# A change to a kernel

A Trainium2 kernel in raw Bass. Each change is traced through the code before it is run; then its result is given, and at the end why.

## The inputs

From the reference program:

~~~python
D_MODEL = 1024
BATCH = 1
SEQ = 512
DEPTH = 1
HEAD_DIM = 128
MIX_WIDTH = D_MODEL
GDN_WIDTH = MIX_WIDTH // 2
RET_WIDTH = MIX_WIDTH - GDN_WIDTH
GDN_HEADS = GDN_WIDTH // HEAD_DIM
RET_HEADS = RET_WIDTH // HEAD_DIM
SHORT_CONV = 4
FFN_CONV = 3
D_FF = ((8 * D_MODEL // 3 + 255) // 256) * 256
CHUNK = 64
RET_ROPE_BASE = 10000.0
EPS = 1e-6
IN_SPLITS = (GDN_WIDTH, GDN_WIDTH, GDN_WIDTH, GDN_WIDTH, GDN_HEADS, GDN_HEADS,
             RET_WIDTH, RET_WIDTH, RET_WIDTH, RET_WIDTH)
IN_COLS = 4 * GDN_WIDTH + 2 * GDN_HEADS + 4 * RET_WIDTH
DEPTH_2 = 2
N_MIXERS = 3
HEAD_DIM_2 = 64
BLOCK = 128
D_FF_2 = 4 * D_MODEL
A_HEADS = D_MODEL // HEAD_DIM_2
A_GROUPS = ((128, 1, 6), (512, 4, 5), (2048, 16, 5))
B_HEADS = D_MODEL // (2 * HEAD_DIM_2)
C_HEADS = D_MODEL // HEAD_DIM_2
C_KV_HEADS = 4
C_GROUP = C_HEADS // C_KV_HEADS
GRID_W = 64
ROPE_THETA = 10000.0
AXIS_ROPE_DIM = HEAD_DIM_2 // 2
NUM_BUCKETS = 32
REL_MAX_DISTANCE = 1024
REL_BIAS_HEADS = A_HEADS
def setup_inputs(seed=0):
    out = dict(first_inputs(seed))
    for name, value in second_inputs(seed + 1).items():
        if name != "x":
            out[name + "_2"] = value
    return out
def setup_inputs(seed=0):
    import zlib
    import numpy as np
    out = dict(_drawn_inputs(seed))
    spreads = {}
    factors = {'gdn_norm_w': 5.841,
     'mlp_norm_w': 3.957,
     'norm_mix_g_2': 4.802,
     'norm_final_g_2': 8.258,
     'b_lambda_2': 5.019,
     'b_subln_g_2': 45.772,
     'norm_mlp_g_2': 3.367}
    for name, (base, spread) in spreads.items():
        noise = np.random.default_rng([zlib.crc32(name.encode()), seed]).standard_normal(out[name].shape)
        drawn = base * np.exp(spread * noise) if base else spread * noise
        out[name] = __import__('jax').numpy.asarray(drawn.astype(out[name].dtype))
    for name, factor in factors.items():
        out[name] = (out[name] * factor).astype(out[name].dtype)
    return out
~~~

## The kernel

This version passes the check below. Parts that the changes do not touch are left out, as marked.

~~~python
import math
from contextlib import ExitStack
import numpy as np
import concourse.bass as bass
from concourse import mybir
F32 = mybir.dt.float32
F32R = mybir.dt.float32r
ALU = mybir.AluOpType
ACT = mybir.ActivationFunctionType
AX_X = mybir.AxisListType.X
P = 128
SEQ = 512
D = 1024
KD = D // P
TOK = SEQ // P
EPS = 1e-6
# ... lines 17 to 28 left out
B_SLOTS = 4
# ... lines 30 to 35 left out
    half = BUCKETS // 2
# ... lines 37 to 81 left out
        at, n = CONST_AT[name]
# ... lines 83 to 147 left out
        self.kt, self.upg, self.cols, self.step, self.iters = kt, upg, cols, step, iters
        self.per = len(cols) * upg
        self.u0, self.g0 = Projection.units, Projection.groups
        Projection.units += self.per * iters
        Projection.groups += len(cols) * iters
        self.norm = False
def build(nc, t, out):
# ... lines 155 to 158 left out
    def sb(name, shape, dt=F32):
        return ctx.enter_context(nc.sbuf_tensor(name, shape, dt))
    def region(*specs):
        with ExitStack() as own:
            return [own.enter_context(nc.sbuf_tensor(n, s, d)) for n, s, d in specs]
    with ctx:
        hT = sb("hT", [P, KD, SEQ])
        raw = sb("raw", [P, 2, UNIT])
        w_hi = sb("w_hi", [P, 2, UNIT], F32R)
        w_lo = sb("w_lo", [P, 2, UNIT], F32R)
# ... lines 169 to 174 stand in the diff
        both_w = sb("both_w", [P, KD])
# ... lines 176 to 181 stand in the diff
            return v
        ident, upper, ones = const("ident"), const("upper"), const("ones")
        mean_head, mean_model = const("mean_head"), const("mean_model")
        eps = const("eps")
        def par_col(name, n=0):
            return par[:, PAR_AT[name] + n:PAR_AT[name] + n + 1]
        def tiles_of(v):
            return [v[:, k, :] for k in range(v.shape[1])]
        _, x_rows = region(("x_behind", [P, KD, SEQ], F32), ("x_rows", [P, TOK, D], F32))
# ... lines 191 to 196 stand in the diff
        g_m, g_dT = (hT[:, 4 * i:4 * i + 4, :].rearrange("p c (h d) -> p c h d", h=4) for i in range(2))
        _, ab_raw, ab_both, one_hot, rel_bias, bias_rows = region(
# ... lines 199 to 201 left out
        _, a_q, a_k, a_near, a_vb, a_stage, a_pT = region(
# ... lines 203 to 211 left out
        weighted_sq = a_stage[:, 0, :]
# ... lines 213 to 216 left out
        _, b_parts = region(("parts_behind", [P, 2 * KD, SEQ], F32), ("b_parts", [P, 4, B_SLOTS, SEQ], F32R))
# ... lines 218 to 242 left out
        z_four, z_tok, z_top = a_stat[:, 0:64], a_stat[:, 64:88].rearrange("p (x c g) -> p x c g", x=2, g=3), a_stat[:, 88:92]
# ... lines 244 to 253 left out
        r_model, r_head = r_cols[:, 0:TOK], r_cols[:, TOK:TOK + 8 * TOK]
        sq4 = scratch[:, 4:8, :]
# ... lines 256 to 258 left out
        ab_rows = bias_rows[0:16, 2 * SEQ:3 * SEQ]
        bank = [ctx.enter_context(nc.psum_tensor(f"bank{i}", [P, SEQ], F32)) for i in range(8)]
        proj_bank = bank[0:4]
        consts_loaded, rest_loaded = sem("consts_loaded"), sem("rest_loaded")
# ... lines 263 to 270 left out
        h_ready = sem("h_ready")
        norm_sq, norm_six, norm_two, norm_r, norm_hi, norm_lo = (
            sem(n) for n in ("norm_sq", "norm_six", "norm_two", "norm_r", "norm_hi", "norm_lo"))
# ... lines 274 to 278 left out
        def at(name):
            if name not in stages:
                stages[name] = sem(name)
            return stages[name]
# ... lines 283 to 287 left out
        p_ret = [Projection(w_in, KD, 1, (8 + 2 * n, 9 + 2 * n), 2, 1) for n in range(4)]
# ... lines 289 to 296 left out
        p_qkvs, p_o, p_in, p_dn = [], [], [], []
# ... lines 298 to 382 left out
        B_TILES = [(u, tile) for u, (kind, r) in enumerate(UNIT_KINDS[1]) if kind < 2 for tile in range(2)]
        LEVEL_BESIDE = {1: [("qk", 0)], 2: [("kt", 1)], 3: [("kt", 2)], 5: [("vt", 2)], 6: [("vt", 3)]}
# ... lines 385 to 391 stand in the diff
        ring += [("l2", n) for n in range(8)]
        ring += [("gram", c) for c in range(TOK)] + [("vt", 0), ("vt", 1)]
        ring += [("A0", c) for c in range(TOK)] + [("kt", 0)]
        for n in range(1, LEVELS):
            ring += [("P", n, 0), ("P", n, 1)] + ([("T", n - 1, 2), ("T", n - 1, 3)] if n > 1 else []) + [("P", n, 2), ("P", n, 3)]
            ring += LEVEL_BESIDE.get(n, []) + [("Z", n, c) for c in range(TOK)] + ([BEHIND_LEVEL[n]] if n in BEHIND_LEVEL else [])
            if n < LEVELS - 1:
                ring += [("T", n, 0), ("T", n, 1)]
        for c in range(TOK):
            ring += ([("ks", c)] if c else []) + AFTER_KS.get(c, []) + [("rs", c, 1), ("u", c), ("rs", c, 0)]
            ring += ([("ds", c)] if c < TOK - 1 else []) + [("rs", c, 2), ("rs", c, 3), ("o", c)]
# ... lines 403 to 409 stand in the diff
            ring += [("pv", a_last(A_VALUES[step]))] if step in A_VALUES and a_last(A_VALUES[step]) is not None else []
            ring += [("av",) + A_STAGED[step]] if step in A_STAGED else []
            ring += [("z_tok",)] if step in A_GROUPS else []
            ring += [("zb", 0), ("zb", 1)] if step in A_SPREAD else []
        ring += [("pt", 10, e) for e in range(2)] + [("zb", 2), ("av", 3, 1), ("pv", 6), ("pv", 7)]
        ring += norm_ring(4)
        ring += norm_ring(5)
        for step in range(B_STEPS):
            ring += [("bs", B_SCORES[step], j) for j in range(2)] if step in B_SCORES else []
            ring += [("at", B_TURNED[step])] if step in B_TURNED else []
            ring += [("bo", B_VALUES[step][0])] if step in B_VALUES and B_VALUES[step][1][-1] == TOK - 1 else []
            ring += [("bv", B_STAGED[step], tile) for tile in range(2)] if step in B_STAGED else []
            ring += [("brms", 0)] if B_SUMS.get(step) == 3 else []
            ring += [("brms_b", h) for h in B_ROWS.get(step, ())]
        ring += [("at", 27), ("bv", 3, 0), ("bv", 3, 1), ("bs", 30, 0), ("bs", 30, 1), ("at", 28), ("bs", 31, 0), ("bs", 31, 1)]
        ring += [("bo", 6), ("at", 29), ("brms", 1), ("at", 30), ("at", 31)] + [("brms_b", h) for h in B_HEADS[1]]
        ring += [("bo", 7), ("brms", 2)] + [("brms_b", h) for h in B_HEADS[2]]
# ... lines 427 to 434 stand in the diff
        BANKS.update({("y", 4 * half + c): ((4, 5, 6, 7), (1, 2, 3, 4))[half][c:c + 1] for half in range(2) for c in range(TOK)})
        BANKS.update({name: tuple(range(8)) for name in MIXER_RING})
# ... lines 437 to 441 left out
        for n, key in enumerate(ring):
# ... lines 443 to 448 left out
        def ring_group(pe, key):
            b, free, before = ring_slot(key)
            if before:
                pe.wait_ge(free, before)
            return b
        def ring_filled(ins):
            ins.then_inc(ring_ready, 1)
        def ring_read(eng, key):
            b, free, before = ring_slot(key)
            eng.wait_ge(ring_ready, ring_at[key] + 1)
            return b
        def ring_done(eng, ins, key):
            b, free, before = ring_slot(key)
            ins.then_inc(free, 1)
            eng.wait_ge(free, before + 1)
        def ring_taken(eng, key):
            b, free, before = ring_slot(key)
            eng.wait_ge(free, before + 1)
# ... lines 467 to 480 left out
        def own_act(act, ins):
            own(act, ins, a_own)
        def own_dve(dve, ins):
            own(dve, ins, d_own)
        def values_summed(eng, n):
            tile = a_last(n)
            if tile is None:
# ... lines 488 to 491 left out
            eng.wait_ge(bank_free, ph.g0 + n + 3)
        PARTS = ((0, 4), (4, 6), (6, 8))
# ... lines 494 to 499 stand in the diff
            ins.then_inc(what, 1)
            eng.wait_ge(what, value)
        SMALL = {n: g_small[:, i, :] for i, n in enumerate(
            ("z", "e", "l", "g", "beta", "gcum", "glast", "eg", "egl", "cd", "neg_gcum", "neg_beta_eg"))}
        a_log_b, dt_b = (par[:, PAR_AT[n]:PAR_AT[n] + GDN_HEADS] for n in ("a_log", "dt"))
        ab = g_small[:, 12:14, :].rearrange("p a (c e) -> p (a c) e", e=8)
# ... lines 506 to 509 left out
        def over(v, n):
            return v.unsqueeze(1).broadcast_to([v.shape[0], n, v.shape[1]])
# ... lines 512 to 520 left out
        def weight_loads(sp, ph):
            def round_(it, first):
                for j in range(1 if first else 0, ph.per):
                    g, q = divmod(j, ph.upg)
                    if not first or j >= 2:
                        sp.wait_ge(lo_ready, it * ph.per + ph.u0 + j - 1)
# ... lines 527 to 545 left out
        def input_part(eng, i):
            tiles = slice(*PARTS_IN[i])
            eng.dma_start(hT[:, tiles, :], t["x_tiles"][:, tiles, :]).then_inc(x_loaded[i], 16)
# ... lines 549 to 553 left out
        def _(sp):
# ... lines 555 to 567 left out
        def mixer_pool(pool):
# ... lines 569 to 572 left out
                done(pool, pool.tensor_tensor(sq4[:, n % 4, :], proj[:, n, :], proj[:, n, :], ALU.mult), at("l2_sq"), n + 1)
            for half in range(2):
                group_left(pool, p_ret[half], 1)
                pool.wait_ge(at("l2_scaled"), 4 * half + 4)
                for row in range(2):
                    pool.dma_start(turned[row::2, 4 * half:4 * half + 4, :], proj[1 - row::2, 16 + 4 * half:20 + 4 * half, :]).then_inc(
                        at("pairs_turned%d" % half), 16)
            pool.wait_ge(w_used, p_ret[3].u0 + 2)
# ... lines 581 to 587 left out
            pool.dma_start(hT[:, 4:8, :], t["x_tiles"][:, 4:8, :]).then_inc(at("x_loaded_again"), 16)
            pool.wait_ge(ring_ready, ring_at[("ro", RET_HEADS - 1)] + 1)
            pool.dma_start(hT[:, 0:4, :], t["x_tiles"][:, 0:4, :]).then_inc(at("x_loaded_again"), 16)
# ... lines 591 to 593 left out
        def norm_pool(pool, n):
            two, i = scratch[:, 0:2, :], ADDED[n]
            pool.wait_ge(norm_sq, 3 * NORM[n] + 1)
            done(pool, pool.tensor_tensor(two, two, scratch[:, 2:4, :], ALU.add), at("norm_four"), i + 1)
            pool.wait_ge(norm_sq, 3 * NORM[n] + 2)
            done(pool, pool.tensor_tensor(two, two, scratch[:, 4:6, :], ALU.add), at("norm_pairs"), i + 1)
            pool.tensor_tensor(scratch[:, 0, :], scratch[:, 0, :], scratch[:, 1, :], ALU.add).then_inc(norm_six, 1)
# ... lines 601 to 626 left out
        def _(pool):
# ... lines 628 to 651 left out
        def project(pe, ph, hi, lo, tiles_ready=None, norm=None, pairs_ready=None, order=range(KD), between=None, begun=0):
            def three(j, g, tile, k, src, start, final):
                return products(proj_bank[2 * g + tile], j, tile, k, hi[src], lo[src], start, final)
            def round_(it, by_tile):
                for g in range(2):
                    pe.wait_ge(bank_free, it * 2 + ph.g0 + g + 1)
                    for q in range(ph.upg):
# ... lines 659 to 665 left out
                        else:
                            pe.wait_ge(lo_ready, it * ph.per + ph.u0 + j + 1)
# ... lines 668 to 687 left out
                        else:
                            for tile in range(2):
                                for k in range(ph.kt):
                                    src = q * ph.kt + k
                                    if second and (tile, k) == (0, 4):
                                        pe.wait_ge(lo_ready, 2)
# ... lines 694 to 702 stand in the diff
                            norm_sums(pe, norm)
                    if between and g == 0:
                        between()
# ... lines 706 to 711 left out
            elif ph.iters > begin:
                with pe.Fori(begin, ph.iters) as it:
# ... lines 714 to 738 stand in the diff
            b = ring_group(pe, key)
            for k, n in enumerate(tiles):
                ins = one_head_sums(pe, b, k, squares(n), ready, n, weight)
            ring_filled(ins)
        def one_head_sums(pe, b, k, square, ready, n, weight):
            pe.wait_ge(ready, n + 1)
# ... lines 745 to 747 left out
        def four_transposes(pe, key, src):
            b = ring_group(pe, key)
# ... lines 750 to 752 left out
        def four_products(pe, key, lhsT, rhs):
# ... lines 754 to 756 left out
            ring_filled(ins)
        def decay_rows(pe):
            b = ring_group(pe, ("gc",))
# ... lines 760 to 762 left out
            ring_filled(nc.tensor.matmul(b[:, 16:32], ones, SMALL["g"], start=True, stop=True))
            for c in range(2):
                four_products(pe, ("R", c), lambda h: col("g", c, h).broadcast_to([P, P]), lambda h: upper)
            ring_taken(pe, ("gc",))
            for c in range(2, TOK):
                four_transposes(pe, ("R", c), lambda h: col("gcum", c, h).broadcast_to([P, P]))
# ... lines 769 to 776 stand in the diff
                for half in HALVES:
                    ins = nc.tensor.matmul(b[half, h * cols:(h + 1) * cols], lhsT(h, half), rhs(h, half), start=True, stop=True)
            ring_filled(ins)
        def side_turned(pe, key, src, halves):
            b = ring_group(pe, key)
# ... lines 782 to 784 left out
            ring_filled(ins)
        def crossed_products(pe, name, n, two, parts, cols, lhsT, rhs):
            b = [ring_group(pe, (name, n, 2 * two + k)) for k in range(2)]
# ... lines 788 to 957 left out
        def output(pe, ph, unit, k, hi, lo, ready):
            if k == 0:
                pe.wait_ge(bank_free, ph.g0 + unit + 1)
                pe.wait_ge(lo_ready, ph.u0 + unit + 1)
            pe.wait_ge(ready[0], ready[1] + k + 1)
# ... lines 963 to 985 left out
        def layer_a_tensor(pe):
            ph = p_qkvs[0]
            for step in range(A_STEPS):
                u, tile, k = step // (2 * KD), step // KD % 2, step % KD
                attention_a_parts(pe, step)
                if step % (2 * KD) == 0:
                    pe.wait_ge(lo_ready, ph.u0 + u + 1)
# ... lines 993 to 998 left out
                elif k == 0:
                    if u <= 2:
                        pe.wait_ge(bank_free, ph.g0 + u + 1)
                    elif tile == 0:
                        pe.wait_ge(at("a_tile0"), u)
                    else:
                        pe.wait_ge(bank_free, ph.g0 + u + 2)
                ins = products(proj_bank[2 * (u == 1) + tile], u, tile, k, N_HI[k], N_LO[k], k == 0, k == KD - 1)
# ... lines 1007 to 1015 stand in the diff
            for unit, k in A_OUT:
                if (unit, k) == (0, 1):
                    values_staged(pe, 3, 1)
                elif (unit, k) == (1, 0):
                    ring_taken(pe, ("av", 3, 0))
                    ring_taken(pe, ("av", 3, 1))
# ... lines 1022 to 1024 left out
                elif (unit, k) == (0, 3):
                    weighted_values(pe, 10)
            project(pe, p_o[0], ATT_HI, ATT_LO, begun=1)
        def attention_a_parts(pe, step):
            if step in A_SCORES:
# ... lines 1030 to 1032 left out
                if second:
                    pe.wait_ge(bank_free, p_qkvs[0].g0 + u + 3)
# ... lines 1035 to 1065 left out
        def values_staged(pe, r, part):
            if part == 0:
                pe.wait_ge(*((at("a_tile0"), 12) if r == 3 else (bank_free, p_qkvs[0].g0 + (2, 5, 10)[r] + 3)))
# ... lines 1069 to 1092 left out
        def layer_b_tensor(pe):
            ph = p_qkv
            for step in range(B_STEPS):
                u, tile, k = step // (2 * KD), step // KD % 2, step % KD
                attention_b_parts(pe, step)
                if step % (2 * KD) == 0:
                    pe.wait_ge(lo_ready, ph.u0 + u + 1)
# ... lines 1100 to 1105 left out
                elif k == 0:
                    if u <= 2:
                        pe.wait_ge(bank_free, ph.g0 + u + 1)
                    elif tile == 0:
                        pe.wait_ge(at("b_tile0"), u)
                    else:
                        pe.wait_ge(bank_free, ph.g0 + u + 2)
                ins = products(proj_bank[2 * (u == 1) + tile], u, tile, k, N_HI[k], N_LO[k], k == 0, k == KD - 1)
                if k == KD - 1:
# ... lines 1115 to 1122 stand in the diff
            output_b(pe, 0, 0)
            block_scores(pe, 30)
            output_b(pe, 0, 1)
# ... lines 1126 to 1151 left out
        def output_b(pe, unit, k):
            ph = p_o[1]
            if k == 0:
                pe.wait_ge(lo_ready, ph.u0 + unit + 1)
                if unit:
                    for tile in range(2):
                        ring_taken(pe, ("bv", 3, tile))
# ... lines 1159 to 1166 left out
                four_transposes(pe, ("bv", r, tile), lambda i: b_stage[:, tile, i * P:(i + 1) * P])
# ... lines 1168 to 1218 left out
        def _(pe):
# ... lines 1220 to 1256 left out
            def rows_of_output(n):
                half, c = divmod(n, TOK)
                pe.wait_ge(h_ready, KD + 4 * half + 4)
# ... lines 1260 to 1262 left out
            pe.wait_ge(norm_two, ADDED[7] + 1)
# ... lines 1264 to 1266 left out
            pe.wait_ge(norm_sq, 3 * NORM[7] + 4)
# ... lines 1268 to 1273 left out
        def split_hi(act, v0, s, it=0, per=0):
            act.wait_ge(w_loaded[s], it * (8 * per) + 16 * (v0 // 2 + 1))
            if v0 >= 2:
                act.wait_ge(w_used, it * per + v0 - 1)
            act.activation(w_hi[:, s, :], raw[:, s, :], ACT.Copy).then_inc(hi_ready, 1)
            act.wait_ge(hi_ready, it * per + v0 + 1)
        def split_lo(dve, v0, s, it=0, per=0):
            dve.wait_ge(hi_ready, it * per + v0 + 1)
            dve.tensor_tensor(w_lo[:, s, :], raw[:, s, :], w_hi[:, s, :].bitcast(F32), ALU.subtract).then_inc(lo_ready, 1)
# ... lines 1283 to 1332 left out
        def group_tile(eng, ph, it, g, tile):
            if tile == 0:
                eng.wait_ge(tile0_ready, it * 2 + ph.g0 + g + 1)
            else:
                eng.wait_ge(w_used, it * ph.per + ph.u0 + (g + 1) * ph.upg)
# ... lines 1338 to 1343 left out
        def next_split(eng, n, split, j):
            ph = residual_from[n]
            split(eng, ph.u0 + ph.iters * ph.per + j, j)
# ... lines 1347 to 1354 left out
        def norm_scalar(act, n):
            ph = residual_from.get(n)
            if ph:
                own_splits(act, ph, split_hi)
            if n == 0:
                first_inputs_scalar(act)
            for part, (a, b) in enumerate(PARTS) if n else ():
                if part == 1:
                    next_split(act, n, split_hi, 0)
                residual_part(act, n, part)
                if n in SPLIT:
                    for f in range(a, b):
                        done(act, act.activation(n_hi[:, f, :], hT[:, f, :], ACT.Copy, scale=input_weight(n, f)),
                             norm_hi, KD * SPLIT[n] + f + 1)
# ... lines 1369 to 1384 stand in the diff
                done(act, act.activation(n_hi[:, f, :], hT[:, f, :], ACT.Copy, scale=input_weight(0, f)), norm_hi, f + 1)
            for i, (f, end) in enumerate(PARTS_IN):
# ... lines 1387 to 1390 left out
                if i == 3:
                    act.dma_start(consts[:, 0:FIRST_CONSTS], t["consts"][:, 0:FIRST_CONSTS]).then_inc(consts_loaded, 16)
# ... lines 1393 to 1422 left out
        def last_norm_vector(dve):
# ... lines 1424 to 1432 left out
            for f in (6, 7):
# ... lines 1434 to 1440 left out
                if f == 6:
                    dve.wait_ge(norm_six, ADDED[7] + 1)
                    dve.wait_ge(norm_sq, 3 * NORM[7] + 3)
                    done(dve, dve.tensor_tensor(scratch[:, 0, :], scratch[:, 0, :], scratch[:, 6, :], ALU.add), norm_two, ADDED[7] + 1)
            b = ring_read(dve, ("norm", 7))
            ring_done(dve, dve.tensor_reduce(r_model, b[:, 0:2 * TOK].rearrange("p (x c) -> p c x", x=2), AX_X, ALU.add), ("norm", 7))
# ... lines 1447 to 1453 left out
        def norm_vector(dve, n):
# ... lines 1455 to 1466 left out
            else:
# ... lines 1468 to 1470 left out
                done(dve, dve.tensor_tensor(two, two, scratch[:, 2:4, :], ALU.add), at("norm_four"), 1)
                dve.wait_ge(norm_sq, 2)
                done(dve, dve.tensor_tensor(two, two, scratch[:, 4:6, :], ALU.add), at("norm_pairs"), 1)
                done(dve, dve.tensor_tensor(scratch[:, 0, :], scratch[:, 0, :], scratch[:, 1, :], ALU.add), norm_six, 1)
            if n == 2:
                weighted_squares(dve, 0, 5)
                next_split(dve, n, split_lo, 1)
                two_sums_vector(dve)
                split_lo(dve, p_qkvs[0].u0 + 2, 0)
                two_norms_vector(dve)
                return
            dve.wait_ge(norm_sq, 3 * NORM[n] + 3)
# ... lines 1483 to 1497 stand in the diff
                if f == 0:
                    ins = dve.tensor_scalar(weighted_sq, scratch[:, f, :], two_sums[:, f:f + 1], None, ALU.mult)
                else:
                    ins = dve.scalar_tensor_tensor(weighted_sq, scratch[:, f, :], two_sums[:, f:f + 1], weighted_sq, ALU.mult, ALU.add)
                own_dve(dve, ins)
        def two_sums_vector(dve):
            weighted_squares(dve, 5, KD)
            two = scratch[:, 0:2, :]
# ... lines 1506 to 1529 stand in the diff
        def conv_gates_scalar(act):
            wide = lambda a, b: proj[:, a:b, :]
            act.wait_ge(at("conv_done"), 6)
            for a, b, name in ((0, 8, "silu_qk"), (8, 12, "silu_v")):
                done(act, act.activation(wide(a, b), wide(a, b), ACT.Silu), at(name), 1)
        def gates_scalar(act):
            S = SMALL
            act.wait_ge(at("z_ready"), 1)
            own_act(act, act.activation(S["e"], S["z"], ACT.Abs))
            own_act(act, act.activation(S["e"], S["e"], ACT.Exp, scale=-1.0))
            done(act, act.activation(S["l"], S["e"], ACT.Ln, bias=ones[:, 0:1]), at("ln_ready"), 1)
            done(act, act.activation(a_log_b, a_log_b, ACT.Exp), at("ealog_ready"), 1)
            done(act, act.activation(by_head(S["beta"]), ab[:, :, 4:8], ACT.Exp, scale=-1.0), at("exp_b"), 1)
        def decays_scalar(act):
            S = SMALL
            ring_taken(act, ("gc",))
            done(act, act.activation(S["eg"], S["gcum"], ACT.Exp), at("eg_ready"), 1)
            done(act, act.activation(S["cd"], S["glast"], ACT.Exp), at("cd_ready"), 1)
            for c in range(TOK):
                b = ring_read(act, ("R", c))
                done(act, act.activation(g_eR[:, c], quad(b), ACT.Exp), at("eR_ready"), c + 1)
            act.wait_ge(at("egl_diff"), 1)
            done(act, act.activation(S["egl"], S["egl"], ACT.Exp), at("egl_ready"), 1)
            for c in range(TOK):
                ring_taken(act, ("R", c))
                for h in range(4):
# ... lines 1556 to 1561 stand in the diff
            for n in range(4 * half, 4 * half + 4):
                b = ring_read(act, ("l2", n))
                ring_done(act, act.activation(r_length[:, n, :], b[:, :], ACT.Ln, bias=eps), ("l2", n))
            four = r_length[:, 4 * half:4 * half + 4, :]
            done(act, act.activation(four, four, ACT.Exp, scale=-0.5), at("l2_r"), half + 1)
        def head_roots(act, key, n):
            b = ring_read(act, key)
            ring_done(act, act.activation(r_head[:, 4 * n:4 * n + 16], b[:, 0:16], ACT.Sqrt, bias=eps), key)
        def silu_gates(act, ph, tile, k):
            group_left(act, ph, 1)
            gates = proj[:, tile:tile + 4, :]
# ... lines 1573 to 1743 left out
        def layer_b_scalar(act):
# ... lines 1745 to 1748 left out
            def high(h):
                ring_taken(act, ("brms_b", h))
                if h == 0:
                    act.wait_ge(ring_ready, ring_at["bs", 23, 1] + 1)
# ... lines 1753 to 1769 left out
                    b = ring_read(act, ("bv", r, tile))
                    ring_done(act, act.activation(b_v[:, 2 * r + tile], quad(b), ACT.Copy), ("bv", r, tile))
# ... lines 1772 to 1776 left out
            def square(h):
                if h == 4:
                    act.wait_ge(w_used, ph.u0 + 12)
# ... lines 1780 to 1787 left out
            def block_taken(n):
                h, i = divmod(n, 4)
                b = ring_read(act, ("at", n))
                if h >= 2:
                    act.wait_ge(ring_ready, ring_at[("bo", h - 2)] + 1)
# ... lines 1793 to 1835 left out
        def _(act):
# ... lines 1837 to 1842 left out
            done(act, act.activation(ab_hi, ab_raw[:, :, :], ACT.Copy), at("ab_hi"), 1)
            def conv_last_tap(it, g):
                for tile in range(2):
# ... lines 1846 to 1851 left out
                    done(act, act.activation(proj[:, bass.ds(it * 4 + n, 1), :], taken[:, n, :].unsqueeze(1), ACT.Copy, scale=w),
                         at("conv_y"), it * 4 + n + 1)
# ... lines 1854 to 1860 stand in the diff
            silu_gates(act, p_gate, 12, 1)
            rounds(act, p_ret[2], a_own, 0, split_hi, no_group)
            rounds(act, p_ret[3], a_own, 0, split_hi, no_group, leave=True)
            mixer_scalar(act)
            rounds(act, p_out, a_own, 0, split_hi, no_group)
            norm_scalar(act, 1)
            act.wait_ge(at("ffn_taps_loaded"), 16)
            for half in range(2):
                ffn_scalar(act, half)
                rounds(act, p_down[half], a_own, 0, split_hi, no_group)
# ... lines 1871 to 1880 left out
            act.wait_ge(norm_r, NORM[7] + 1)
# ... lines 1882 to 1884 left out
        def ffn_vector(dve, half):
# ... lines 1886 to 1895 left out
            def group(it, g):
                for tile in range(2):
                    n = 2 * g + tile
                    dve.wait_ge(ff_y, it * 4 + 4 * r0 + n + 1)
                    for back in (1, 2):
# ... lines 1901 to 1903 left out
                        if back == 1 or tile == 0:
                            own_dve(dve, ins)
                done(dve, ins, at("convolved"), it * 2 + 2 * r0 + g + 1)
                if g == 1:
# ... lines 1908 to 1911 left out
                    for tile in range(2):
                        dve.wait_ge(ff_hi_ready, it * 2 + 2 * r0 + tile + 1)
                        done(dve, dve.tensor_tensor(ff_lo[:, bass.ds(it * 2 + tile, 1), :], scratch[:, tile:tile + 1, :],
                                                    ff_hi[:, bass.ds(it * 2 + tile, 1), :].bitcast(F32), ALU.subtract),
                             ff_lo_ready, it * 2 + 2 * r0 + tile + 2)
# ... lines 1917 to 1927 stand in the diff
            dve.wait_ge(at("ln_ready"), 1)
            own_dve(dve, dve.scalar_tensor_tensor(S["l"], S["z"], 0.0, S["l"], ALU.max, ALU.add))
# ... lines 1930 to 1933 left out
            own_dve(dve, dve.tensor_scalar(S["beta"], S["beta"], 1.0, None, ALU.add))
            own_dve(dve, dve.reciprocal(S["beta"], S["beta"]))
# ... lines 1936 to 2075 left out
        def copies(dve, ph, tile0, between=None, leave=False, after=None):
            def group(it, g):
                for tile in range(2):
                    b = group_tile(dve, ph, it, g, tile)
                    n = 2 * g + tile
                    ins = dve.tensor_tensor(proj[:, bass.ds(it * 4 + tile0 + n, 1), :], b[:, :].unsqueeze(1), rstd[:, :].unsqueeze(1), ALU.mult)
                    if tile == 0:
                        own_dve(dve, ins)
                free_group(dve, ins, ph, it, g)
                if after and g == 1:
                    after()
            rounds(dve, ph, d_own, 2, split_lo, no_group, group, between, leave)
# ... lines 2088 to 2114 left out
        def layer_a_vector(dve):
            ph = p_qkvs[0]
            def taken_tile(u, tile):
# ... lines 2118 to 2120 left out
                else:
                    dve.wait_ge(w_used, ph.u0 + u + 1)
# ... lines 2123 to 2143 left out
            def scores(n):
# ... lines 2145 to 2154 left out
                for e, (group, hh) in enumerate(a_heads(n)):
                    b = ring_read(dve, ("s", n, e))
                    for k, i in enumerate(tiles):
                        if group == 0:
                            bias = a_near[:, hh, 0 if i == 0 else 2 if i == TOK - 1 else 1, :]
                        else:
                            bias = (a_cls, a_far)[group - 1][:, hh, :]
# ... lines 2162 to 2199 left out
                ring_done(dve, dve.tensor_tensor(four, b[:, 0:64].rearrange("p (e i) -> p e i", i=TOK), over(fold_mask[:, 0:4], 16), ALU.mult), ("z_tok",))
# ... lines 2201 to 2268 left out
        def layer_b_vector(dve):
            ph = p_qkv
            sums, neg_lam, sub = b_small[:, 40:42], b_small[:, 42:43], b_small[:, 43:44]
            def taken_tile(u, tile):
# ... lines 2273 to 2275 left out
                else:
                    dve.wait_ge(w_used, ph.u0 + u + 1)
                if kind == 2 and r and tile == 0:
                    dve.wait_ge(ring_ready, ring_at[("bv", r - 1, 1)] + 1)
                src, roots = proj_bank[2 * (u == 1) + tile][:, :], rstd[:, :]
                if kind < 2 and r >= 2:
                    dve.wait_ge(ring_ready, ring_at["bs", 4 * (2 * r + tile - B_SLOTS) + 3, 1] + 1)
# ... lines 2283 to 2386 left out
        def _(dve):
# ... lines 2388 to 2417 left out
            def bias_taken(n):
                b, (c0, c1) = ring_read(dve, ("bias", n)), RB_PARTS[n]
                ring_done(dve, dve.tensor_copy(bias_rows[:, c0:c1], b[0:HEADS, 0:c1 - c0]), ("bias", n))
            bias_taken(0)
            bias_taken(1)
            def gates():
                gate_inputs(dve)
                bias_taken(2)
                bias_taken(3)
# ... lines 2427 to 2433 stand in the diff
            rotated(dve, 0)
            copies(dve, p_ret[2], 24, lambda: grams_vector(dve))
            rotated(dve, 1)
            first_inverse(dve)
            copies(dve, p_ret[3], 28, lambda: [values_beta(dve, c) for c in range(2)], leave=True)
# ... lines 2439 to 2477 left out
~~~

## The check

Each version is built for the chip and then run in the instruction-level simulator with its race detector on. The run must end, and the outputs must be finite and agree with the reference within bounds. A version can fail by a data race, a semaphore race, a deadlock, NaN or inf, wrong values, a read of memory that it has not written, or a refusal by the build. The simulator fills memory that was never written with NaN and refuses most reads of bytes that still belong to an earlier tile. The race detector takes semaphore waits and drains, with what follows from them, as order. Queue order serves between TensorE's matmuls and transposes, except in the row-tile case below; on another engine it does not order a compute instruction's write after an earlier compute instruction's read, whatever the distance. It also counts as data races, when nothing orders them, two engines on one PSUM bank and 32-partition quadrant, reads included; two matmuls from different row tiles of one tiling mode into one bank and quadrant; and two Pool instructions in which different Q7 cores both read or both write the same 16 partitions, the cores being counted from each operand's start partition. A wait on an engine's compute instruction covers its earlier compute instructions. Most reads of SBUF or PSUM bytes last written under another tensor's name are refused, padding included.

## Change 1, to the kernel above

~~~diff
--- before.py
+++ after.py
@@ -169,6 +169,7 @@
         consts = sb("consts", [P, CONST_COLS])
         par = sb("par", [P, PAR_N])
         ffn_w = sb("ffn_w", [P, FFN_CONV_ROWS])
+        (scratch_r,) = region(("scratch_r", [P, KD, SEQ], F32R))
         scratch = sb("scratch", [P, KD, SEQ])
         rstd = sb("rstd", [P, SEQ])
         r_cols = sb("r_cols", [P, TOK + 8 * TOK])
@@ -176,6 +177,7 @@
         two_sums = sb("two_sums", [P, KD])
         b_mark = sb("b_mark", [P, 2])
         act_mark = sb("act_mark", [P, 1])
+        ones_r = sb("ones_r", [P, P], F32R)
         def const(name, shape=None):
             at, n = CONST_AT[name]
             v = consts[:, at:at + n]
@@ -191,6 +193,7 @@
         (h_w,) = region(("h_w", [P, KD, SEQ], F32))
         n_hi, n_lo, ff_hi, ff_lo = region(("n_hi", [P, KD, SEQ], F32R), ("n_lo", [P, KD, SEQ], F32R),
                                           ("ff_hi", [P, KD * 2, SEQ], F32R), ("ff_lo", [P, KD * 2, SEQ], F32R))
+        _, length_hi = region(("length_behind", [P, 4 * KD + 8, SEQ], F32), ("length_hi", [P, KD, SEQ], F32R))
         g_A, g_kd, g_X, g_rp, proj, g_u, g_S, g_small = region(
             ("g_A", [P, TOK, 4, P], F32), ("g_kd", [P, TOK, 4, P], F32), ("g_X", [P, TOK, 4, P], F32), ("g_rp", [P, TOK, SEQ], F32),
             ("proj", [P, 32, SEQ], F32), ("g_u", [P, 4, P], F32), ("g_S", [P, 4, P], F32), ("g_small", [P, 14, 16], F32))
@@ -385,7 +388,7 @@
         BEHIND_LEVEL = {2: ("qk", 1), 3: ("qk", 2), 4: ("qk", 3)}
         AFTER_KS = {1: [("rv", c) for c in range(TOK)], 2: [("ro", 0)], 3: [("ro", 1)]}
         def norm_ring(n):
-            return [("norm", n), ("norm_b", n)]
+            return [("norm", n)]
         ring = []
         ring += norm_ring(0) + [("ab",), ("bias", 0), ("bias", 1), ("ab_turned",), ("bias", 2), ("bias", 3), ("gc",)]
         ring += [("R", c) for c in range(TOK)]
@@ -403,7 +406,7 @@
         ring += [("ro", 2), ("ro", 3), ("rms", 0)] + [("rms_b", n) for n in range(4)] + [("rms", 1)]
         ring += [("rms_b", n) for n in range(4, 8)]
         ring += norm_ring(1)
-        ring += [("norm", 2), ("norm_b", 2), ("norm_b", 3)]
+        ring += [("norm", 2), ("norm", 3)]
         for step in range(A_STEPS):
             ring += [("s", A_SCORES[step], e) for e in range(2)] if step in A_SCORES else []
             ring += [("pt", A_TURNED[step], e) for e in range(2)] if step in A_TURNED else []
@@ -427,8 +430,8 @@
         ring += norm_ring(6)
         ring += [("y", 0), ("norm", 7)] + [("y", n) for n in (4, 1, 5, 2, 6, 3, 7)]
         BANKS = {"s": (4, 5), "pt": (6, 7), "pv": (2,), ("pv", 6): (6,), ("pv", 7): (7,), "av": (3,), ("av", 0, 1): (2,), ("av", 1, 1): (2,), ("av", 2, 1): (2,), ("av", 3, 1): (2,),
-                 "z_tok": (4,), ("zb", 0): (4,), ("zb", 1): (5,), ("zb", 2): (4,), ("norm", 2): (4,), ("norm_b", 2): (7,),
-                 ("norm_b", 3): (5,), "bs": (4, 5), "at": (6,), "bo": (7,), ("bo", 7): (5,), "bv": (2, 3),
+                 "z_tok": (4,), ("zb", 0): (4,), ("zb", 1): (5,), ("zb", 2): (4,), ("norm", 2): (4,), ("norm", 3): (5,),
+                 "bs": (4, 5), "at": (6,), "bo": (7,), ("bo", 7): (5,), "bv": (2, 3),
                  "brms_b": (2, 3), ("brms", 0): (2, 3), ("brms", 1): (7,), ("brms", 2): (6,), ("norm", 7): (0,)}
         BANKS.update({("brms_b", n): (4, 5) for n in B_HEADS[1]})
         BANKS.update({("brms_b", n): (4, 7) for n in B_HEADS[2]})
@@ -494,6 +497,17 @@
         NORM = {n: i for i, n in enumerate((0, 1, 2, 4, 5, 6, 7))}
         ADDED = {n: i for i, n in enumerate((0, 1, 4, 5, 6, 7))}
         SPLIT = {0: 0, 1: 1, 2: 2, 4: 3, 5: 4, 6: 5}
+        SUMMED = {n: i for i, n in enumerate((0, 1, 2, 3, 4, 5, 6))}
+        def sum_parts(n):
+            if n == 3:
+                return scratch_r[:, 6, :], scratch_r[:, 7, :]
+            return scratch_r[:, 4, :], scratch_r[:, 5, :]
+        def sum_high(act, n, square_sum):
+            done(act, act.activation(sum_parts(n)[0], square_sum, ACT.Copy), at("sum_hi"), SUMMED[n] + 1)
+        def sum_low(dve, n, square_sum):
+            hi, lo = sum_parts(n)
+            dve.wait_ge(at("sum_hi"), SUMMED[n] + 1)
+            done(dve, dve.tensor_tensor(lo, square_sum, hi.bitcast(F32), ALU.subtract), at("sum_lo"), SUMMED[n] + 1)
         def residual_part(eng, n, part):
             group_left(eng, residual_from[n], part + 1)
         def done(eng, ins, what, value):
@@ -694,9 +708,7 @@
                                     ins = three(j, g, tile, k, src, src == 0, src == at_last)
                                     if tile == 0 and src == at_last:
                                         ins.then_inc(tile0_ready, 1)
-                                    if by_tile and norm is not None and (tile, k) == ((0, 1) if norm else (1, 0)):
-                                        norm_spread(pe, norm)
-                                    elif by_tile and norm == 0 and (tile, k) == (0, 7):
+                                    if by_tile and norm == 0 and (tile, k) == (0, 7):
                                         norm_sums(pe, 0)
                         ins.then_inc(w_used, 1)
                         if by_tile and j == 0 and norm:
@@ -714,25 +726,10 @@
                     round_(it, False)
         def norm_sums(pe, n):
             b = ring_group(pe, ("norm", n))
-            if n == 0:
-                pe.wait_ge(consts_loaded, 16)
-            pe.wait_ge(norm_two, ADDED[n] + 1)
-            for c in range(TOK):
-                ins = nc.tensor.matmul(b[:, c:c + 1], scratch[:, 0, c * P:(c + 1) * P], mean_model[:, 0:1], start=True, stop=True)
-            ring_filled(ins)
-        def norm_spread(pe, n):
-            pe.wait_ge(norm_r, NORM[n] + 1)
-            spread(pe, ("norm_b", n), r_model, 0)
-            if n == 2:
-                spread(pe, ("norm_b", 3), r_head, 0)
-        def two_sums_of(pe):
-            b = ring_group(pe, ("norm", 2))
-            pe.wait_ge(at("two_summed"), 1)
-            for c in range(TOK):
-                nc.tensor.matmul(b[:, c:c + 1], scratch[:, 0, c * P:(c + 1) * P], mean_model[:, 0:1], start=True, stop=True)
-                ins = nc.tensor.matmul(b[:, TOK + c:TOK + c + 1], weighted_sq[:, c * P:(c + 1) * P], mean_model[:, 0:1],
-                                       start=True, stop=True)
-            ring_filled(ins)
+            pe.wait_ge(at("sum_lo"), SUMMED[n] + 1)
+            hi, lo = sum_parts(n)
+            nc.tensor.matmul(b[:, :], ones_r[:, :], hi, start=True, stop=False)
+            ring_filled(nc.tensor.matmul(b[:, :], ones_r[:, :], lo, start=False, stop=True))
         def spread(pe, key, r, n):
             four_transposes(pe, key, lambda c: r[:, 4 * n + c:4 * n + c + 1].broadcast_to([P, P]))
         def head_sums(pe, key, squares, ready, tiles, weight):
@@ -769,8 +766,9 @@
         def unit_lengths(pe, half):
             for n in range(4 * half, 4 * half + 4):
                 b = ring_group(pe, ("l2", n))
-                pe.wait_ge(at("l2_sq"), n + 1)
-                ring_filled(nc.tensor.matmul(b[:, :], ones, sq4[:, n % 4, :], start=True, stop=True))
+                pe.wait_ge(at("l2_lo"), n + 1)
+                nc.tensor.matmul(b[:, :], ones_r[:, :], length_hi[:, n, :], start=True, stop=False)
+                ring_filled(nc.tensor.matmul(b[:, :], ones_r[:, :], scratch_r[:, 4 + n % 4, :], start=False, stop=True))
         def side_products(pe, key, cols, lhsT, rhs):
             b = ring_group(pe, key)
             for h in range(4):
@@ -1007,9 +1005,8 @@
                 if k == KD - 1:
                     ins.then_inc(w_used if tile else tile0_ready, 1)
                 if u == 1 and (tile, k) == (0, 7):
-                    two_sums_of(pe)
-                elif u == 1 and (tile, k) == (1, 1):
-                    norm_spread(pe, 2)
+                    norm_sums(pe, 2)
+                    norm_sums(pe, 3)
             shares_turned(pe, 10)
             shares_spread(pe, 2)
             pe.wait_ge(bank_free, ph.g0 + 11 + 3)
@@ -1115,8 +1112,6 @@
                     ins.then_inc(w_used if tile else tile0_ready, 1)
                 if step == 2 * KD - 1:
                     norm_sums(pe, 5)
-                elif step == 2 * KD + 1:
-                    norm_spread(pe, 5)
             block_turned(pe, 27)
             pe.wait_ge(bank_free, ph.g0 + 11 + 3)
             values_turned(pe, 3)
@@ -1369,16 +1364,26 @@
                 squared(act, n, part)
             if n == 0:
                 act.wait_ge(consts_loaded, 16)
-            own_act(act, act.activation(act_mark[:, :], eps, ACT.Sqrt))
+                own_act(act, act.activation(ones_r[:, :], ones, ACT.Copy))
+            act.preload_act_table_set("natural_log_exp_and_others")
+            if n == 2:
+                next_split(act, n, split_hi, 1)
+                act.wait_ge(at("two_summed"), 1)
+                sum_high(act, 2, scratch[:, 0, :])
+                sum_high(act, 3, weighted_sq)
+                split_hi(act, p_qkvs[0].u0 + 2, 0)
+                act.wait_ge(at("two_means"), 1)
+                for v, ready in ((rstd, norm_r), (root_a, at("in_place_root"))):
+                    own_act(act, act.activation(v[:, :], v[:, :], ACT.Ln))
+                    done(act, act.activation(v[:, :], v[:, :], ACT.Exp, scale=-0.5), ready, NORM[2] + 1 if ready is norm_r else 1)
+                return
+            act.wait_ge(norm_two, ADDED[n] + 1)
+            sum_high(act, n, scratch[:, 0, :])
             if n:
                 next_split(act, n, split_hi, 1)
-            if n == 2:
-                split_hi(act, p_qkvs[0].u0 + 2, 0)
-                ring_taken(act, ("norm", 2))
-                done(act, act.activation(r_cols[:, 0:2 * TOK], r_cols[:, 0:2 * TOK], ACT.Sqrt), at("two_roots"), 1)
-                return
             b = ring_read(act, ("norm", n))
-            ring_done(act, act.activation(r_model, b[:, 0:TOK], ACT.Sqrt, bias=eps), ("norm", n))
+            ring_done(act, act.activation(rstd[:, :], b[:, :], ACT.Ln, bias=eps, scale=1.0 / D), ("norm", n))
+            done(act, act.activation(rstd[:, :], rstd[:, :], ACT.Exp, scale=-0.5), norm_r, NORM[n] + 1)
         def first_inputs_scalar(act):
             def high(f):
                 act.wait_ge(x_loaded[PART_OF[f]], 16)
@@ -1483,15 +1488,14 @@
             own_dve(dve, dve.tensor_tensor(scratch[:, 6, :], scratch[:, 6, :], scratch[:, 7, :], ALU.add))
             dve.wait_ge(norm_six, ADDED[n] + 1)
             done(dve, dve.tensor_tensor(scratch[:, 0, :], scratch[:, 0, :], scratch[:, 6, :], ALU.add), norm_two, ADDED[n] + 1)
+            sum_low(dve, n, scratch[:, 0, :])
             if n:
                 next_split(dve, n, split_lo, 1)
-            ring_taken(dve, ("norm", n))
-            done(dve, dve.reciprocal(r_model, r_model), norm_r, NORM[n] + 1)
             if n == 0:
                 dve.wait_ge(at("ab_hi"), 1)
                 done(dve, dve.tensor_tensor(ab_lo, ab_raw[:, :, :], ab_hi.bitcast(F32), ALU.subtract), at("ab_lo"), 1)
-            b = ring_read(dve, ("norm_b", n))
-            ring_done(dve, dve.tensor_copy(rstd[:, :], b[:, :]), ("norm_b", n))
+            dve.wait_ge(norm_r, NORM[n] + 1)
+        root_a = scratch[:, 3, :]
         def weighted_squares(dve, a, b):
             for f in range(a, b):
                 dve.wait_ge(norm_sq, 3 * NORM[2] + 1 + sum(f >= end for _, end in PARTS))
@@ -1506,24 +1510,22 @@
             for f in (2, 4, 6):
                 own_dve(dve, dve.tensor_tensor(two, two, scratch[:, f:f + 2, :], ALU.add))
             done(dve, dve.tensor_tensor(scratch[:, 0, :], scratch[:, 0, :], scratch[:, 1, :], ALU.add), at("two_summed"), 1)
+            sum_low(dve, 2, scratch[:, 0, :])
+            sum_low(dve, 3, weighted_sq)
         def two_norms_vector(dve):
             b = ring_read(dve, ("norm", 2))
-            own_dve(dve, dve.tensor_scalar(r_model, b[:, 0:TOK], EPS, None, ALU.add))
-            ring_done(dve, dve.scalar_tensor_tensor(r_head[:, 0:TOK], r_model, EPS, b[:, TOK:2 * TOK], ALU.mult, ALU.add), ("norm", 2))
-            dve.wait_ge(at("two_roots"), 1)
-            r = r_cols[:, 0:2 * TOK]
-            done(dve, dve.reciprocal(r, r), norm_r, NORM[2] + 1)
-            b = ring_read(dve, ("norm_b", 3))
-            ring_done(dve, dve.tensor_copy(rstd[:, :], b[:, :]), ("norm_b", 3))
+            ring_done(dve, dve.tensor_scalar(root_a, b[:, :], 1.0 / D, EPS, ALU.mult, ALU.add), ("norm", 2))
+            b = ring_read(dve, ("norm", 3))
+            own_dve(dve, dve.tensor_scalar(rstd[:, :], b[:, :], 1.0 / D, None, ALU.mult))
+            ring_taken(dve, ("norm", 2))
+            ring_done(dve, dve.scalar_tensor_tensor(rstd[:, :], root_a, EPS, rstd[:, :], ALU.mult, ALU.add), ("norm", 3))
+            done(dve, dve.tensor_copy(b_mark[:, 0:1], b_mark[:, 1:2]), at("two_means"), 1)
+            dve.wait_ge(norm_r, NORM[2] + 1)
         def in_place(dve, tiles):
-            b = ring_read(dve, ("norm_b", 2))
+            dve.wait_ge(at("in_place_root"), 1)
             for f in tiles:
-                ins = dve.scalar_tensor_tensor(hT[:, f, :], hT[:, f, :], par_col("final_norm", f), b[:, :], ALU.mult, ALU.mult)
-                if f < KD - 1:
-                    done(dve, ins, h_ready, f + 1)
-                else:
-                    ring_done(dve, ins, ("norm_b", 2))
-                    done(dve, dve.tensor_copy(b_mark[:, 0:1], b_mark[:, 1:2]), h_ready, KD)
+                ins = dve.scalar_tensor_tensor(hT[:, f, :], hT[:, f, :], par_col("final_norm", f), root_a, ALU.mult, ALU.mult)
+                done(dve, ins, h_ready, f + 1)
         rn2 = scratch[:, 6:8, :]
         def head_tile(n):
             return proj[:, n if n < 4 else 12 + n, :]
@@ -1556,6 +1558,15 @@
                     act.activation(g_dT[:, c, h, :], g_dT[:, c, h, :], ACT.Exp, bias=col("neg_gcum", c, h))
                     ins = act.activation(g_m[:, c, h, :], g_m[:, c, h, :], ACT.Exp, bias=col("gcum", c, h), scale=-1.0)
                 done(act, ins, at("decay_ready"), c + 1)
+        def lengths_high(act, half):
+            for n in range(4 * half, 4 * half + 4):
+                done(act, act.activation(length_hi[:, n, :], proj[:, n, :], ACT.Square), at("l2_hi"), n + 1)
+        def lengths_low(dve, half):
+            for n in range(4 * half, 4 * half + 4):
+                dve.wait_ge(at("l2_sq"), n + 1)
+                dve.wait_ge(at("l2_hi"), n + 1)
+                done(dve, dve.tensor_tensor(scratch_r[:, 4 + n % 4, :], sq4[:, n % 4, :], length_hi[:, n, :].bitcast(F32), ALU.subtract),
+                     at("l2_lo"), n + 1)
         def reciprocal_lengths(act, half):
             if half == 0:
                 act.wait_ge(at("bias_stored"), 16)
@@ -1854,7 +1865,9 @@
             rounds(act, p_conv, a_own, 0, split_hi, conv_last_tap)
             conv_gates_scalar(act)
             rounds(act, p_gate, a_own, 0, split_hi, no_group, between=lambda: gates_scalar(act))
+            lengths_high(act, 0)
             decays_scalar(act)
+            lengths_high(act, 1)
             rounds(act, p_ret[0], a_own, 0, split_hi, no_group, between=lambda: reciprocal_lengths(act, 0))
             reciprocal_lengths(act, 1)
             rounds(act, p_ret[1], a_own, 0, split_hi, no_group)
@@ -1917,11 +1930,10 @@
             rounds(dve, ph, d_own, 6, split_lo, group, scaled)
         def gate_rows(dve):
             b = ring_read(dve, ("ab",))
-            ring_done(dve, dve.tensor_copy(ab_rows, b[0:16, :]), ("ab",))
+            ring_done(dve, dve.tensor_tensor(ab_rows, b[0:16, :], rstd[0:16, :], ALU.mult), ("ab",))
         def gate_inputs(dve):
             b = ring_read(dve, ("ab_turned",))
             ring_done(dve, dve.tensor_reduce(ab, b[:, 0:64].rearrange("p (c w e) -> p c e w", w=2, e=8), AX_X, ALU.add), ("ab_turned",))
-            own_dve(dve, dve.tensor_tensor(ab, ab, r_model.unsqueeze(2).broadcast_to([P, TOK, 8]), ALU.mult))
             done(dve, dve.tensor_tensor(by_head(SMALL["z"]), ab[:, :, 0:4], over(dt_b, TOK), ALU.add), at("z_ready"), 1)
         def gates_vector(dve):
             S = SMALL
@@ -2427,7 +2439,8 @@
                 gates_vector(dve)
             copies(dve, p_gate, 12, gates, after=lambda: decay_sums(dve))
             decays_vector(dve)
-            copies(dve, p_ret[0], 16)
+            lengths_low(dve, 0)
+            copies(dve, p_ret[0], 16, lambda: lengths_low(dve, 1))
             copies(dve, p_ret[1], 20, lambda: lengths_scaled(dve, 0))
             lengths_scaled(dve, 1)
             dve.wait_ge(at("bias_stored"), 16)
~~~

### Trace

1. Hunks, in order.
 - `scratch_r` is allocated in a `region` that closes just before `scratch`, so both names share bytes. `ones_r` adds 512 bytes per partition.
 - `length_hi` lies 40 tiles into the region area, and each tile is 512 fp32 columns.
 - `norm_ring`, the ring and `BANKS` drop `norm_b`. `("norm", 2)` takes bank 4 and `("norm", 3)` bank 5.
 - `SUMMED`, `sum_parts`, `sum_high` and `sum_low` add semaphores `sum_hi` and `sum_lo`.
 - PE: `norm_spread` and `two_sums_of` go, and `norm_sums` becomes two F32R products over 512 columns.
 - PE: `unit_lengths` becomes two F32R products.
 - ScalarE: `norm_scalar` forms `rstd` by Ln and Exp, and `norm_r` moves there.
 - VectorE: `sum_low`, `two_norms_vector` and `in_place` use `root_a = scratch[:, 3, :]`.
 - `lengths_high` and `lengths_low` are new. They are called around `decays_scalar` and `copies(dve, p_ret[0], 16)`.
 - `gate_rows` multiplies by `rstd`, and the `r_model` product in `gate_inputs` goes.

2. Do the sum parts overwrite live squares? For n = 1, Pool adds tiles 4 and 5 under `norm_pairs`, then raises `norm_six`. VectorE waits for that and raises `norm_two`, and ScalarE waits `norm_two` before writing `scratch_r[:, 4, :]`. For n = 2 and 3, `for f in (2, 4, 6)` consumes tiles 2 to 7 before `two_summed`, which ScalarE awaits. Reads of `scratch_r` follow writes under that name. This closes.

3. Counts. `SUMMED` gives 0 to 6 for n = 0 to 6. `sum_hi` and `sum_lo` rise by one each in that order, with 2 before 3. PE waits `sum_lo` at `SUMMED[n] + 1`, which also follows `sum_hi`. The two products use `start=True, stop=False` and then `start=False, stop=True` on one bank, an output of 512 fp32 columns, or one whole 2 KiB bank. The Trainium skill's PSUM page allows this width and lets the second add onto the first.

4. Is the sum scaled correctly? `ones_r` sums over partitions and puts the same value on each. `scale=1.0 / D` with `bias=eps`, Ln, then Exp with scale -0.5 gives the inverse root. For the pair, `root_a` becomes m + EPS, and `rstd` becomes EPS·(m + EPS) + m_w, matching the removed formula. `norm_r` reaches 3 for n = 2. The table preload has no visible definition, so nothing is concluded from its name.

5. Is there a cycle at norm 2? ScalarE splits unit 1, waits `two_summed` and writes both highs. VectorE's `next_split(dve, n, split_lo, 1)` needs only that split, and its `sum_low` needs only the highs. PE runs unit 1 to (0, 7), then sums 2 and 3. VectorE reads both banks and raises `two_means`, which ScalarE awaits. No wait points backwards.

6. `gate_rows`: a PSUM operand of 16 partitions times SBUF `rstd[0:16, :]`, both starting at partition 0. One tensor comes from PSUM, which is legal. `rstd` varies with the token along the columns, so scaling before the turn equals the old scaling after it. VectorE has awaited `norm_r`.

7. `ones_r` copies `ones` after `consts_loaded`, which covers only `0:FIRST_CONSTS`. Whether `ones` lies in that part is left out. This stays open.

8. `length_hi` by address. `proj` follows `g_A`, `g_kd`, `g_X` and `g_rp`. Each has 4·4·128 = 2048 or 4·512 columns, or 4 tiles, so `proj` begins at tile 16. `length_hi` begins at 4·8 + 8 = 40, which is `proj` tile 24, and ends at `proj` tile 31. Those tiles are written by `copies(dve, p_ret[2], 24, ...)` and `copies(dve, p_ret[3], 28, ...)`, which come after the l2 products. Later use does not clash with PE.

9. What lived there before? `bias_rows` is filled by `bias_taken(0)` to `bias_taken(3)`, the last two inside `gates`. Then a DMA reads it and raises `bias_stored` by 16. During this time tiles 0 to 15 hold `n_hi` and `n_lo`, and `proj` 0 to 15 (tiles 16 to 31) are in use. `proj` 16 to 23 are written by `copies` of `p_ret[0]` and `p_ret[1]`, with no VectorE wait on `bias_stored` printed before them. That wait stands directly before `rotated(dve, 0)` and `copies(dve, p_ret[2], 24, ...)`. This points to `proj` 24 to 31 as the place of the bias buffers, which is also where `length_hi` was put. The region line that would fix the offset is left out.

10. Second clue: `reciprocal_lengths` has `if half == 0: act.wait_ge(at("bias_stored"), 16)` before its first write of `r_length`. `r_length` must stay clear of `n_hi`, `n_lo` and `proj` 0 to 23, all live then. So it too most likely occupies the last eight tiles, and its guard exists because the stored rows are there.

11. Is the new ScalarE write guarded? The order is `rounds(act, p_gate, ...)`, `lengths_high(act, 0)`, `decays_scalar(act)`, `lengths_high(act, 1)`, then `rounds(act, p_ret[0], ...)` with `reciprocal_lengths(act, 0)` inside. The first printed ScalarE wait on `bias_stored` comes after both `lengths_high` calls. `lengths_high` itself waits only on its own `l2_hi`. `decays_scalar` waits on `gc`, `R` and `egl_diff`, which carry PE and VectorE progress. No printed wait before the squares carries the completion of the bias store.

12. Trips. n = 0 writes `proj` tile 24, n = 3 tile 27, n = 4 tile 28 and n = 7 tile 31. `ab_rows = bias_rows[0:16, 2 * SEQ:3 * SEQ]` shows that `bias_rows` spans at least three tiles, beside `one_hot`, so some of the eight squares would meet it. The DMA's read of those rows has no order against these ScalarE writes. Even the VectorE copy `bias_taken(3)` follows `gate_inputs`, whose `z_ready` is what `gates_scalar` awaits, so `lengths_high(act, 0)` is not ordered after it by that wait.

13. Low parts. `lengths_low` waits `l2_sq` and `l2_hi`, reads `sq4[:, n % 4, :]` and writes the same bytes as `scratch_r[:, 4 + n % 4, :]`. PE waits `l2_lo`. For n = 4, Pool must rewrite `sq4` slot 0 after PE's product 0; the wait for that is in left-out lines. If `r_length` matches tile for tile, slot n is written after `ring_read` of product n, which closes that pair.

14. `in_place` reads `root_a` after `in_place_root`. `done` raises `h_ready` to f + 1 for each f, so the count still ends at 8.

15. Weighing. The norm rework closes in order, counts and values. The weak place is `length_hi`: ScalarE writes `proj` tiles 24 to 31 before any wait on `bias_stored`, while the surrounding guards indicate that the bias rows are still there for the store. The bias region's offset is not printed, so this is an inference from those guards rather than a proof. The hidden place of `ones` is a smaller risk. The forecast is an unordered ScalarE write against the bias store's read, reported as a data race.

Verdict before the run: it fails with a data race (chance of passing: 36 in 100).

### Result

The version failed with a data race.

~~~text
RaceCondition: Single-core race (core 0)
WRITE(length_hi) without proper synchronization with prior op READ(bias_rows) that updates bias_stored to 16, but this WRITE only waited on bias_stored >= 0. The prior op is SDMA packets on SWDGE queue 0 (qPoolDynamic) engines 0,1,2,3,4,5,6,7,8,9,10,11,12,13,14,15 (#5 on engine 0).
Prior Instruction I-672 :  PL DMACopy wait:S[ring_free6]>=2 out=[dt.float32@bias_table_set:[[1664, 16], [1, 1664]]] in=[dt.float32@bias_rows_set:[[1664, 16], [1, 1664]]] queue=qPoolDynamic mode=Copy oob_is_err=True cce_op=AluOpType.bypass single_packet=False ant_dge_precooked=False  update:S[bias_stored]+=16
Current Instruction I-8187 : ACT Activation wait:S[l2_hi]>=3 out=[dt.float32r@length_hi_set+1536:[[4096, 128], [1, 512]]] in=[dt.float32@proj_set+1536:[[16384, 128], [1, 512]], 0, 1, 0] func=ActivationFunctionType.Square  update:S[l2_hi]++1
~~~

## Trying a fix

Steps 8 to 12 found it. `length_hi_set+1536` is tile 3, the write for n = 3 under `l2_hi>=3`. `bias_rows_set` is the source of the Pool store that raises `bias_stored` to 16. The missing order belongs in `lengths_high`, ahead of its first square.

~~~diff
--- before.py
+++ after.py
@@ -1560,4 +1560,6 @@
                 done(act, ins, at("decay_ready"), c + 1)
         def lengths_high(act, half):
+            if half == 0:
+                act.wait_ge(at("bias_stored"), 16)
             for n in range(4 * half, 4 * half + 4):
                 done(act, act.activation(length_hi[:, n, :], proj[:, n, :], ACT.Square), at("l2_hi"), n + 1)
~~~

All eight squares now follow the full count of the store. Its own wait on `ring_free6` places it after `bias_taken(3)`, and so after the matmuls that fed it. The new risk is a cycle, if Pool issued the store behind the l2 squares. VectorE's old wait before `p_ret[2]` makes a store issued after Pool's `p_ret[3]` wait impossible, so it likely precedes them. Faults in the low parts or later norms, not yet reached, weigh more. Chance of passing: 66 in 100.

The patched version passed the check.

The run confirms that the wait in `lengths_high` cures the fault; the patched version was not run on a chip. It keeps the whole change. It gives up the chance for ScalarE to run the squares, and `decays_scalar` behind them, beside the store; squares 0 to 2 may not need that. Tying `ring_free6` to `bias_taken(3)` and placing the store before Pool's squares are guesses at left-out lines. The remaining wait in `reciprocal_lengths` is now redundant.

## Why change 1 failed

The check takes semaphore waits, and what follows from them, as order. The Trainium skill's DMA page adds that only the full completion count means that a transfer has landed.

Before the change, ScalarE passed the wait at the head of `reciprocal_lengths` before its first write of `r_length`; the change writes `length_hi` ahead of that wait.

On a chip a late DMA could store squares in the bias table. The Trainium skill's architecture page calls unsynchronised access a real hazard; how often it would strike is not run.

The trace in hindsight. The forecast was right, by the real cause. Steps 11 and 12 decided it, and they hold.

Steps 9 and 10 placed the bias rows and `r_length` by inference, since the lines that place them are left out. The message confirms the overlap for `bias_rows`, not for `r_length`. The 1664 columns are 3.25 tiles, in line with step 12's "at least three tiles".

Step 1 is wrong in one line: `sum_low` does not use `root_a`; it reads the sum that it is given and writes a part of `scratch_r`. The failure did not turn on it.

Step 7's open place of `ones` and step 13's left-out wait raised no complaint: the patched version touches neither and passes the check.

To carry over. When a change puts a new buffer by offset over an existing SBUF region and a compute instruction writes it earlier than the old user did, find every earlier access that may still be open on those bytes and check that a wait or an explicit drain, the writing engine's own or one that it follows through another engine, orders the first new write after it; for a DMA such as this store, a wait for the full count does that.
